# A change to a kernel

A Trainium2 kernel in Tile for eight cores. Each change is traced through the code before it is run; then its result is given, and at the end why.

## The inputs

From the reference program:

~~~python
D_MODEL = 1024
BATCH = 1
SEQ = 512
DEPTH = 2
HEAD_DIM = 64
BLOCK = 128
A_GROUPS = ((128, 1), (512, 4), (2048, 16))
A_HEADS = 8
A_TOTAL_HEADS = len(A_GROUPS) * A_HEADS
B_Q_HEADS = 8
B_KV_HEADS = 2
B_WINDOW = 128
C_HEADS = 8
C_Q_RANK = 256
C_KV_RANK = 128
C_NOPE = 64
C_ROPE = 32
C_V = 64
ROPE_BASE = 10000.0
REL_BUCKETS = 32
REL_MAX_DIST = 2048
N_REL_HEADS = A_TOTAL_HEADS + B_Q_HEADS
N_BRANCH = 3
BRANCH_WIDTH = 512
D_FF = 2816
CONV_WIDTH = 3
ALPHA = (2 * DEPTH) ** 0.25
BETA = (8 * DEPTH) ** -0.25
LN_EPS = 1e-5
RMS_EPS = 1e-6
NEG = -1e30
A_QKV_COLS = len(A_GROUPS) * 3 * A_HEADS * HEAD_DIM
B_Q_COLS = B_Q_HEADS * HEAD_DIM
B_KV_COLS = 2 * B_KV_HEADS * HEAD_DIM
C_DQ_COLS = C_Q_RANK
C_DKV_COLS = C_KV_RANK + C_ROPE
GATE_COLS = N_BRANCH * D_MODEL
D_IN = IN_SPLITS[-1] + GATE_COLS
kernel_name = "hybrid_dilated_swa_mla_convglu_block"
_drawn_inputs = setup_float32
def setup_float32(seed: int = 0) -> dict:
    key = jax.random.key(0)
    ks = jax.random.split(key, 20)
    f32 = jnp.float32
    nrm = lambda k, shape, scale: jax.random.normal(k, shape, f32) * scale
    return {
        'x': jax.random.normal(ks[0], (BATCH, SEQ, D_MODEL), f32),
        'rel_table': nrm(ks[1], (REL_BUCKETS, N_REL_HEADS), 0.2),
        'w_in': nrm(ks[2], (DEPTH, D_MODEL, D_IN), D_MODEL ** -0.5),
        'b_gate': nrm(ks[3], (DEPTH, GATE_COLS), 0.01),
        'sinks': nrm(ks[4], (DEPTH, B_Q_HEADS), 0.5),
        'q_norm_g': 1.0 + nrm(ks[5], (DEPTH, C_Q_RANK), 0.05),
        'kv_norm_g': 1.0 + nrm(ks[6], (DEPTH, C_KV_RANK), 0.05),
        'w_uq': nrm(ks[7], (DEPTH, C_Q_RANK, C_HEADS * (C_NOPE + C_ROPE)), C_Q_RANK ** -0.5),
        'w_ukv': nrm(ks[8], (DEPTH, C_KV_RANK, C_HEADS * (C_NOPE + C_V)), C_KV_RANK ** -0.5),
        'w_branch': nrm(ks[9], (DEPTH, N_BRANCH, BRANCH_WIDTH, D_MODEL), BRANCH_WIDTH ** -0.5 * BETA),
        'w_out': nrm(ks[10], (DEPTH, D_MODEL, D_MODEL), D_MODEL ** -0.5 * BETA),
        'ln1_g': 1.0 + nrm(ks[11], (DEPTH, D_MODEL), 0.05),
        'ln1_b': nrm(ks[12], (DEPTH, D_MODEL), 0.01),
        'w_ffn_up': nrm(ks[13], (DEPTH, D_MODEL, 2 * D_FF), D_MODEL ** -0.5),
        'conv_w': nrm(ks[14], (DEPTH, CONV_WIDTH, 2 * D_FF), CONV_WIDTH ** -0.5),
        'conv_b': nrm(ks[15], (DEPTH, 2 * D_FF), 0.01),
        'w_ffn_down': nrm(ks[16], (DEPTH, D_FF, D_MODEL), D_FF ** -0.5 * BETA),
        'ln2_g': 1.0 + nrm(ks[17], (DEPTH, D_MODEL), 0.05),
        'ln2_b': nrm(ks[18], (DEPTH, D_MODEL), 0.01),
    }
def setup_float32(seed=0):
    import zlib
    import numpy as np
    out = dict(_drawn_inputs(seed))
    spreads = {}
    factors = {'rel_table': 8.0,
     'b_gate': 8.0,
     'sinks': 8.0,
     'q_norm_g': 8.0,
     'kv_norm_g': 8.0,
     'w_uq': 2.96,
     'ln1_b': 3.887,
     'conv_b': 8.0,
     'ln2_b': 4.029}
    for name, (base, spread) in spreads.items():
        noise = np.random.default_rng([zlib.crc32(name.encode()), seed]).standard_normal(out[name].shape)
        drawn = base * np.exp(spread * noise) if base else spread * noise
        out[name] = __import__('jax').numpy.asarray(drawn.astype(out[name].dtype))
    for name, factor in factors.items():
        out[name] = (out[name] * factor).astype(out[name].dtype)
    return out
def setup_inputs():
    return {k: jnp.asarray(v).astype(jnp.bfloat16) for k, v in setup_float32(0).items()}
~~~

## The kernel

This version passes the check below. Parts that the changes do not touch are left out, as marked.

~~~python
import math
import ml_dtypes
import numpy as np
import concourse.bass as bass
from concourse import mybir
BF = mybir.dt.bfloat16
F32 = mybir.dt.float32
HF = mybir.dt.float16
A = mybir.AluOpType
AF = mybir.ActivationFunctionType
AX = mybir.AxisListType.X
G = [list(range(8))]
NEG = -1e30
ALPHA = 4.0 ** 0.25
# ... lines 15 to 18 left out
def _dbg(name, ap):
    pass
# ... lines 21 to 39 left out
def kernel(tc, ins, outs):
    nc = tc.nc
    bf = ml_dtypes.bfloat16
    pid = nc.partition_id()
    sync, vec, act, pool, pe = nc.sync, nc.vector, nc.scalar, nc.gpsimd, nc.tensor
# ... lines 45 to 52 left out
    L = oh_np.shape[1]
# ... lines 54 to 65 left out
    rope_q = np.concatenate([np.ones((64, 512), np.float32), np.concatenate([cos, cos], 1).T, np.concatenate([-sin, sin], 1).T], 0)
    rope_q_d = nc.inline_tensor(np.ascontiguousarray(rope_q), name="cst_rq")
    mask4_np = (p[:, None] % 4 == np.arange(4)[None, :]).astype(np.float32) / 16
    mask4_d = nc.inline_tensor(mask4_np, name="cst_m4")
    scratch = nc.dram_tensor("toep", [128, L], BF)
    with tc.sbuf_pool(name="cst", bufs=1) as cp, tc.sbuf_pool(name="wgt", bufs=1) as wp, \
            tc.sbuf_pool(name="sb", bufs=1) as sb, tc.psum_pool(name="ps", bufs=1) as pp:
# ... lines 73 to 78 stand in the diff
        cst = cp.tile([128, cst_np.shape[1]], BF, name="cst")
        sync.dma_start(out=cst[:, 0:256], in_=cst_d[:, 0:256])
        ident = cst[:, 0:128]
        ones = cst[:, 128:256]
        perm = cst[:, 256:768].rearrange("p (b i) -> p b i", b=4)
        cauT = cst[:, 768:896]
        cauQ = cst[:, 896:1024]
        negt = cst[:, 1024:1152]
        id16 = cst[:, 1152:1280]
        inv_n = cp.tile([128, 1], BF, name="inv_n")[:]
        vec.memset(inv_n, 1.0 / 1024.0)
        xnat = sb.tile([128, 4, 1024], BF, name="xnat", tag="P")
        for tb in range(4):
            sync.dma_start(out=xnat[:, tb, :], in_=ins["x"][0, 128 * tb:128 * tb + 128, :])
        turn = [None]
        def ld(**kw):
            d = sync.dma_start(**kw)
            if turn[0] is not None:
                after(d, turn[0])
        def load_c(l):
            t = wp.tile([128, 8, 416], BF, name="w_c")
            src = ins["w_in"][l, :, 5376:5792].rearrange("(k p) n -> p k n", p=128)
            for h in range(2):
                ld(out=t[:, 4 * h:4 * h + 4, :], in_=src[:, 4 * h:4 * h + 4, :])
            return t
        def load_in(l):
            src = ins["w_in"][l].rearrange("(k p) n -> p k n", p=128)
            a = lambda g, w: g * 1536 + w * 512 + pid * 64
            bq = 4608 + pid * 64
            bk = 5120 + (pid // 4) * 64
            bv = 5248 + (pid // 4) * 64
# ... lines 110 to 117 left out
        def load_gate(l):
            src = ins["w_in"][l].rearrange("(k p) n -> p k n", p=128)
# ... lines 120 to 125 left out
        def load_cu(l):
            wuq = wp.tile([128, 2, 128], BF, name="w_uq")
            ld(out=wuq[:, :, 0:96], in_=ins["w_uq"][l].rearrange("(k p) n -> p k n", p=128)[:, :, bass.ds(pid * 96, 96)])
            wukv = wp.tile([128, 128], BF, name="w_ukv")
            ld(out=wukv[:], in_=ins["w_ukv"][l][:, bass.ds(pid * 128, 128)])
            return wuq, wukv
        def load_br(l):
            wb = wp.tile([128, 3, 8, 128], BF, name="w_br")
            src = ins["w_branch"][l].rearrange("b (h d) n -> d b h n", d=64)
# ... lines 135 to 137 left out
            wo = wp.tile([128, 8, 128], BF, name="w_o")
            ld(out=wo[:], in_=ins["w_out"][l].rearrange("(k p) n -> p k n", p=128)[:, :, bass.ds(pid * 128, 128)])
            return wb, wo
        def load_ff(l):
            wu = wp.tile([128, 8, 704], BF, name="w_u")
            src = ins["w_ffn_up"][l].rearrange("(k p) n -> p k n", p=128)
            for h in range(2):
                ld(out=wu[:, :, 352 * h:352 * h + 352], in_=src[:, :, bass.ds(pid * 352 + 2816 * h, 352)])
            wd = wp.tile([128, 3, 1024], BF, name="w_d")
# ... lines 147 to 155 left out
        ropek = cp.tile([64, 64], F32, name="ropek")
# ... lines 157 to 161 left out
        w_c = load_c(0)
        sync.dma_start(out=cst[:, 256:1280], in_=cst_d[:, 256:1280])
        w_t = load_in(0)
# ... lines 165 to 173 left out
        nhalf = cp.tile([128, 4], F32, name="nhalf")
# ... lines 175 to 178 left out
        w_g = load_gate(0)
# ... lines 180 to 186 left out
        for l in range(2):
            for h in range(2):
                off = pid * 352 + 2816 * h
# ... lines 190 to 194 left out
        xT = sb.tile([128, 8, 512], HF, name="xT", tag="xT")
# ... lines 196 to 204 left out
        xres = sb.tile([128, 512], F32, name="xres", tag="xres")
# ... lines 206 to 208 left out
        tv = cp.tile([128, L], BF, name="tv")
        for g in range(4):
            o0, o1 = int(oh_off[g]), int(oh_off[g + 1])
            ps = psum("ps_tv", "g")
# ... lines 213 to 217 left out
        for g in range(4):
            t = cp.tile([128, widths[g]], BF, name=f"bT{g}")
            src = bass.AP(scratch[:, :].tensor, int(oh_off[g]) + 127, [[L - 1, 128], [1, widths[g]]])
            pool.dma_start(out=t[:], in_=src)
            bT.append(t)
        pm = cp.tile([128, 70], F32, name="pm")
# ... lines 224 to 234 stand in the diff
            vec.tensor_copy(pmc[:], ps[:, 0:48])
            vec.tensor_scalar(pmch[:], ps[:, 0:48], 0.5, None, op0=A.mult)
        col = lambda i: pm[:, i:i + 1]
        bQ = []
        def build_bq():
            for g in range(4):
                wide = widths[g] == 256
                t = cp.tile([128, 512 if wide else 128], BF, name=f"bQ{g}")
                ps = psum("ps_bq", "g")
                pe.matmul(ps[:, 0:128], lhsT=bT[g][:, 0:128], rhs=ident, start=True, stop=True)
                if wide:
                    pe.matmul(ps[:, 128:256], lhsT=bT[g][:, 128:256], rhs=ident, start=True, stop=True)
# ... lines 247 to 253 left out
        v0b = cp.tile([128, 4, 2, 65], HF, name="v0b")
        v12 = cp.tile([128, 4, 2, 65], HF, name="v12")
        vC = cp.tile([128, 4, 65], HF, name="vC")
        vec.memset(v0b[:], 1.0)
        vec.memset(v12[:], 1.0)
# ... lines 259 to 273 stand in the diff
            csend = sb.tile([128, 8, 64], HF, name="csend")
            pool.tensor_copy(wuq[:, :, 96:112], wuq[:, :, 80:96])
            pool.tensor_copy(wuq[:, :, 112:128], wuq[:, :, 64:80])
            with tc.collective(replica_groups=G, shared_outs=[ev_c[:]] + [o[:] for o in oev], sems=4, stream="att") as cc:
                s_c, s_o = cc.sems[0], cc.sems[1:]
# ... lines 279 to 306 stand in the diff
                act.copy(chl[:, 0, :], cn[:])
                vec.tensor_tensor(chl[:, 1, :], cn[:], chl[:, 0, :], op=A.subtract)
                ps = psum("ps_ct", "o")
                for j in range(8):
                    pe.matmul(ps[:, 64 * j:64 * j + 64], lhsT=chl[:, j // 4, 128 * (j % 4):128 * (j % 4) + 128], rhs=ident[0:64, 0:64],
                              start=(j == 0), stop=(j == 7), skip_group_check=True)
                vec.tensor_copy(csend[:].rearrange("p a b -> p (a b)"), ps[:])
                inc = cc.remote_dma_broadcast_einops(ev_c[:], csend[:], remote_sem=s_c, repeat="R p a b -> S p a R b")
                cc.wait_inc(s_c, inc, acquire=[ev_c[:]])
                _dbg(f"csend{l}", csend)
                qk = []
                for j in range(4):
# ... lines 319 to 328 stand in the diff
                    qk.append(t)
                q01, k01, q2b, k2b = qk
                xr = xT[:].rearrange("p k (i r) -> p k r i", r=4)
                ps = psum("ps_v", "g")
# ... lines 333 to 346 stand in the diff
                mod4 = lambda t, lo: t[lo:lo + 64, :].rearrange("p (i r) -> p r i", r=4)
                def s_band(q, k, lo, bq, name):
                    out = []
                    for hb in range(2):
                        ps = psum(name)
                        bias = bq[:] if hb == 0 else bq[:, 256:512].unsqueeze(1).to_broadcast([128, 2, 256])
                        pe.matmul(ps[:], lhsT=ident, rhs=bias, start=True, stop=False, skip_group_check=True)
                        for u in range(2):
                            qb = 2 * hb + u
                            lt = q[lo:lo + 64, 128 * qb:128 * qb + 128]
                            if qb == 0:
                                pe.matmul(ps[:, 128:256], lhsT=lt, rhs=k[lo:lo + 64, 0:128], start=False, stop=True, skip_group_check=True)
                            else:
                                pe.matmul(ps[:, 256 * u:256 * u + 256], lhsT=lt, rhs=k[lo:lo + 64, 128 * qb - 128:128 * qb + 128],
                                          start=False, stop=True, skip_group_check=True)
# ... lines 362 to 404 left out
                rq = sb.tile([128, 512], F32, name="rq")
# ... lines 406 to 454 left out
                def shift_a(o, kb, w):
                    o = o.rearrange("p (i r) -> p r i", r=4)
                    for r in range(4):
                        pe.matmul(o[:, r, :], lhsT=stat_bc(nA, r), rhs=id16[:, 32 * kb:32 * kb + w // 4], start=False, stop=True, skip_group_check=True)
                def shift_b(o, kb, w):
                    for u in range(w // 128):
                        pe.matmul(o[:, 128 * u:128 * u + 128], lhsT=stat_bc(mBb, kb + u), rhs=id16, start=False, stop=True, skip_group_check=True)
                if l:
                    nxt(first_p)
                p1 = p_dil(q01, k01, 64, bT[1], nA, "pt1")
                p2 = p_dil(q2b, k2b, 0, bT[2], nA, "pt2")
                p0 = p_band(q01, k01, 0, bT[0], shift_a, "pt0")
                pB = p_band(q2b, k2b, 64, bT[3], shift_b, "ptB")
                th = []
# ... lines 469 to 478 stand in the diff
                    if extra is not None:
                        vec.tensor_tensor(rl[:], po[:, :, 64], extra[:], op=A.add)
                        vec.reciprocal(rl[:], rl[:])
                    else:
                        vec.reciprocal(rl[:], po[:, :, 64])
                    on = sb.tile([128, 4, 64], HF, name=f"on{b}")
                    vec.tensor_tensor(on[:], po[:, :, 0:64], bcast(rl[:], 64), op=A.mult)
                    pt = psum("ps_ot")
                    if mod:
                        for r in range(4):
                            for h in range(2):
                                pe.matmul(pt[64 * h:64 * h + 64, 0:256].rearrange("p (i r) -> p r i", r=4)[:, r, :], lhsT=on[:, r, :],
                                          rhs=ident[:, 64 * h:64 * h + 64], start=(r == 0), stop=True, skip_group_check=True)
# ... lines 492 to 496 left out
                    inc = cc.remote_dma_broadcast_einops(oev[b][:], osend[b][:], remote_sem=s_o[b], repeat="R p f -> S p R f")
                    cc.wait_inc(s_o[b], inc, acquire=[oev[b][:]])
# ... lines 499 to 521 left out
                for qbs in ((3,), (0, 2), (1,)):
                    ps = psum("ps_sc")
                    off = 0
# ... lines 525 to 529 left out
                    off = 0
# ... lines 531 to 537 left out
                for kbs in ((0,), (1, 3), (2,)):
                    ps = psum("ps_pc")
                    t = sb.tile([128, 512], HF, name=f"pC{kbs[0]}")
                    off = 0
                    for i, kb in enumerate(kbs):
                        n = 512 - 128 * kb
                        for i2, (kk, qq) in enumerate(((kC, qC), (kCl, qC), (kC, qCl))):
                            pe.matmul(ps[:, off:off + n], lhsT=kk[:, 128 * kb:128 * kb + 128], rhs=qq[:, 128 * kb:512],
                                      start=(i == 0 and i2 == 0), stop=False, skip_group_check=True)
                        pe.matmul(ps[:, off:off + 128], lhsT=ident, rhs=cauT, start=False, stop=False, skip_group_check=True)
                        for qb in range(kb, 4):
                            c = off + 128 * (qb - kb)
                            pe.matmul(ps[:, c:c + 128], lhsT=stat_bc(nC, qb), rhs=id16, start=False, stop=True, skip_group_check=True)
                        pC[kb] = t[:, off:off + n]
                        off += n
                    act.activation(t[:, 0:off], ps[:, 0:off], AF.Exp, scale=C_SCALE)
                ps = psum("ps_o", "o")
                po = ps[:, 0:260].rearrange("p (b e) -> p b e", b=4)
                for qb in range(4):
                    for kb in range(qb + 1):
# ... lines 558 to 563 stand in the diff
                for R in range(8):
                    for h in range(2):
                        pe.matmul(pss[h][:, 0:256], lhsT=wb[64 * h:64 * h + 64, b, R, :], rhs=oev[b][64 * h:64 * h + 64, R, :],
                                  start=(R == 0), stop=(R == 7))
                t = sb.tile([128, 512], HF, name=f"prod{b}")
                for h in range(2):
                    vec.scalar_tensor_tensor(t[:, 256 * h:256 * h + 256], th[b][:, 256 * h:256 * h + 256], 1.0, pss[h][:, 0:256], op0=A.add, op1=A.mult)
                if b == 1:
                    vec.tensor_tensor(t[:], t[:], pr_[0][:], op=A.add)
                pr_.append(t)
            mev = [sb.tile([128, 8, 256], HF, name=f"mev{h}") for h in range(2)]
            ms = sb.tile([128, 512], HF, name="ms")
            with tc.collective(replica_groups=G, shared_outs=[m[:] for m in mev], sems=2, stream="mrg") as cc:
                for h in range(2):
                    sl = slice(256 * h, 256 * h + 256)
                    vec.tensor_tensor(ms[:, sl], pr_[2][:, sl], pr_[1][:, sl], op=A.add)
# ... lines 580 to 637 stand in the diff
                for h in range(2):
                    sl = slice(256 * h, 256 * h + 256)
                    for m in range(8):
                        ps = psum("ps_d")
                        for j in range(3):
                            pe.matmul(ps[:, 0:256], lhsT=wd[0:ms_[j], j, 128 * m:128 * m + 128], rhs=hT[j][0:ms_[j], sl], start=(j == 0), stop=(j == 2))
                        if m % 2:
                            vec.tensor_copy(P[h][:, m, :], ps[:, 0:256])
                        else:
# ... lines 647 to 727 stand in the diff
            if W1:
# ... lines 729 to 752 stand in the diff
~~~

## The check

Each version is built for the chip and then run in the instruction-level simulator with its race detector on. The run must end, and the outputs must be finite and agree with the reference within bounds. A version can fail by a data race, a semaphore race, a deadlock, NaN or inf, wrong values, a read of memory that it has not written, or a refusal by the build. The simulator fills memory that was never written with NaN and refuses most reads of bytes that still belong to an earlier tile. Tile gives a tile its slot at its first write; tiles of one tag take their slots in the order in which the code first writes them, while other ready work may be reordered; a deadlock over slots is found when the kernel is built.

## Change 1, to the kernel above

~~~diff
--- before.py
+++ after.py
@@ -73,6 +73,8 @@
         BUFS = {"a": 5, "o": 1, "g": 2}
         def psum(name, tag="a"):
             return pp.tile([128, 512], F32, name=name, tag=tag, bufs=BUFS[tag])
+        def bcast(ap2, n):
+            return ap2.unsqueeze(2).to_broadcast([ap2.shape[0], ap2.shape[1], n])
         def after(dma, ins):
             tc.add_manual_dep(dma.ins, ins.ins.name,
                               mybir.DependencyInfo(mybir.DependencyClass.Sync, mybir.DependencyReason.DATA), reason="load turn")
@@ -224,11 +226,40 @@
         pmc = cp.tile([128, 48], F32, name="pmc")
         pmh = cp.tile([128, 6], F32, name="pmh")
         pmch = cp.tile([128, 48], F32, name="pmch")
+        pmb = cp.tile([128, 64], BF, name="pmb")
+        vgb = cp.tile([128, 2, 16, 2], BF, name="vgb")
+        dgc = [cp.tile([128, 2, 9, 128], HF, name=f"dgc{l}") for l in range(2)]
+        dgL = cp.tile([128, 8, 128], HF, name="dgL")
+        gbrow = cp.tile([2, 1024], BF, name="gbrow")
+        sync.dma_start(out=gbrow[0:1, :], in_=ins["ln2_g"][1].unsqueeze(0))
+        sync.dma_start(out=gbrow[1:2, :], in_=ins["ln2_b"][1].unsqueeze(0))
+        U = [cp.tile([128, 2, 514], HF, name=f"U{j}") for j in range(3)]
+        for u_ in U:
+            pool.memset(u_[:, :, 0:2], 0.0)
+        def diag(eng, l, hf):
+            c0 = 12 * (2 * l + hf)
+            eng.tensor_tensor(dgc[l][:, hf, :, :], ident.unsqueeze(1).to_broadcast([128, 9, 128]),
+                              bcast((pmch if hf else pmc)[:, c0:c0 + 9], 128), op=A.mult)
+        def scale_w(eng, dst, src, gi, k0, k1):
+            n = src.shape[2]
+            eng.tensor_tensor(dst[:, k0:k1, :], src[:, k0:k1, :], bcast(pmb[:, gi + k0:gi + k1], n), op=A.mult)
+        def corr_rows(dst, l, which, parts):
+            ps = psum("ps_cr", "g")
+            off = 0
+            for w, c0, c1 in parts:
+                for k in range(8):
+                    pe.matmul(ps[0:2, off:off + c1 - c0], lhsT=vgb[:, which, 8 * l + k, :], rhs=w[:, k, c0:c1],
+                              start=(k == 0), stop=(k == 7), skip_group_check=True)
+                off += c1 - c0
+            act.copy(dst, ps[0:2, 0:off])
         def params_a():
             ps = psum("ps_pm", "g")
             pe.matmul(ps[:, 0:70], lhsT=prA[:], rhs=ident[0:70, 0:70], start=True, stop=True)
             vec.tensor_copy(pm[:], ps[:, 0:70])
             vec.tensor_scalar(pmh[:], ps[:, 64:70], 0.5, None, op0=A.mult)
+            vec.tensor_copy(pmb[:], ps[:, 0:64])
+            vec.tensor_copy(vgb[:, :, :, 0], pmb[:].rearrange("p (w s k) -> p w s k", w=2, s=2)[:, :, 0, :])
+            vec.tensor_copy(vgb[:, :, :, 1], pmb[:].rearrange("p (w s k) -> p w s k", w=2, s=2)[:, :, 1, :])
         def params_b():
             ps = psum("ps_pm", "g")
             pe.matmul(ps[:, 0:48], lhsT=prB[:], rhs=ident[0:48, 0:48], start=True, stop=True)
@@ -259,15 +290,17 @@
         vec.memset(vC[:], 1.0)
         cn = cp.tile([64, 512], F32, name="cn")
         vec.memset(cn[:], 0.0)
-        def bcast(ap2, n):
-            return ap2.unsqueeze(2).to_broadcast([ap2.shape[0], ap2.shape[1], n])
         def stat_bc(m, j):
             return m[:, j:j + 1].to_broadcast([128, 128])
-        def layer(l, xT, xres, W, nxt):
+        def layer(l, X, W, nxt):
             if l:
-                w_c, w_t, w_g, (wuq, wukv), (wb, wo) = (W[k_] for k_ in ("c", "t", "g", "cu", "br"))
+                w_c, w_t, w_g = W["cS"], W["tS"], W["gS"]
+                (wuq, wukv), (wb, wo) = W["cu"], W["br"]
+                xT, xres, rB, rst, msr = X["y"], X["xr"], X["rB"], X["rst"], X["msr"]
+                crow = W["crow"]
             else:
                 w_c, w_t, w_g, (wuq, wukv), (wb, wo), (wu, wd) = W
+                xT, xres = X
             ev_c = sb.tile([128, 8, 8, 64], HF, name="ev_c")
             oev = [sb.tile([128, 8, 256], HF, name=f"oev{b}") for b in range(3)]
             osend = [sb.tile([128, 256], HF, name=f"osend{b}") for b in range(3)]
@@ -279,28 +312,59 @@
                 xo = sb.tile([128, 8, 64], HF, name="xo")
                 pc = psum("ps_c", "o")
                 pst_ = [psum("ps_t") for _ in range(4)] if l else [None] * 4
-                def mm_t(j, k):
-                    pe.matmul(pst_[j][:], lhsT=w_t[j][:, k, :], rhs=xT[:, k, :], start=(k == 0), stop=(k == 7))
-                for k in range(8):
-                    (pool if l else vec).tensor_copy(xo[:, k, :], xT[:, k, bass.ds(pid * 64, 64)])
-                    pe.matmul(pc[0:64, 0:416], lhsT=xo[:, k, :], rhs=w_c[:, k, :], start=(k == 0), stop=(k == 7))
-                    if l:
+                if l:
+                    for h in range(2):
+                        if h:
+                            vec.tensor_copy(xo[:], xT[:, :, bass.ds(pid * 64, 64)])
+                            own = sb.tile([2, 64], HF, name="own")
+                            vec.tensor_copy(own[:], msr[:, bass.ds(pid * 64, 64)])
+                            rown = sb.tile([1, 64], HF, name="rown")
+                            vec.tensor_copy(rown[:], rB[0:1, bass.ds(pid * 64, 64)])
+                            for k in range(8):
+                                pe.matmul(pc[0:64, 0:416], lhsT=xo[:, k, :], rhs=w_c[:, k, :], start=(k == 0), stop=False, skip_group_check=True)
+                            pe.matmul(pc[0:64, 0:416], lhsT=own[:], rhs=crow[:, 0:416], start=False, stop=True, skip_group_check=True)
+                            prm = psum("ps_rm", "g")
+                            pe.matmul(prm[0:64, 4:5], lhsT=rown[:], rhs=ones[0:1, 0:1], start=True, stop=True, skip_group_check=True)
+                            for r in range(4):
+                                pe.matmul(prm[:, r:r + 1], lhsT=rB[0:1, :].rearrange("p (i r) -> p r i", r=4)[:, r, :], rhs=ones[0:1, 0:1],
+                                          start=False, stop=True, skip_group_check=True)
+                            rm = sb.tile([128, 4], F32, name="rm")
+                            rc = sb.tile([64, 2], F32, name="rc")
+                            vec.tensor_copy(rc[:, 0:1], prm[0:64, 4:5])
+                            vec.tensor_copy(rm[:], prm[:, 0:4])
+                            vec.tensor_tensor(rc[:, 1:2], rc[:, 0:1], rc[:, 0:1], op=A.mult)
+                            rk = sb.tile([64, 64], F32, name="rk")
+                            vec.tensor_scalar(rk[:], ropek[:], rc[:, 0:1], None, op0=A.mult)
                         for j in range(4):
-                            mm_t(j, k)
+                            for k in range(8):
+                                pe.matmul(pst_[j][:, 256 * h:256 * h + 256], lhsT=w_t[j][:, k, :], rhs=xT[:, k, 256 * h:256 * h + 256],
+                                          start=(k == 0 and h == 0), stop=False, skip_group_check=True)
+                    for j in range(4):
+                        pe.matmul(pst_[j][:], lhsT=crow[:, 416 + 128 * j:544 + 128 * j], rhs=msr[:], start=False, stop=True, skip_group_check=True)
+                else:
+                    rk = ropek
+                    for k in range(8):
+                        vec.tensor_copy(xo[:, k, :], xT[:, k, bass.ds(pid * 64, 64)])
+                        pe.matmul(pc[0:64, 0:416], lhsT=xo[:, k, :], rhs=w_c[:, k, :], start=(k == 0), stop=(k == 7))
                 ps = pc
                 ss = sb.tile([64, 2], F32, name="c_ss")
                 junk = sb.tile([64, 256], BF, name="c_junk")
                 act.activation(junk[:], ps[0:64, 0:256], AF.Square, scale=1.0 / 16.0, accum_out=ss[:, 0:1])
                 act.activation(junk[:, 0:128], ps[0:64, 256:384], AF.Square, scale=128.0 ** -0.5, accum_out=ss[:, 1:2])
                 rs = sb.tile([64, 2], F32, name="c_rs")
-                vec.tensor_scalar(ss[:], ss[:], 1e-6, None, op0=A.add)
+                if l:
+                    vec.tensor_scalar(ss[:], ss[:], rc[:, 1:2], 1e-6, op0=A.mult, op1=A.add)
+                else:
+                    vec.tensor_scalar(ss[:], ss[:], 1e-6, None, op0=A.add)
                 pool.tensor_tensor(rs[:], ss[:], nhalf[0:64, 0:2], op=A.pow)
+                if l:
+                    vec.tensor_scalar(rs[:], rs[:], rc[:, 0:1], None, op0=A.mult)
                 vec.scalar_tensor_tensor(cn[:, 0:256], ps[0:64, 0:256], rs[:, 0:1], gqk[:, l, 0:256], op0=A.mult, op1=A.mult)
                 vec.scalar_tensor_tensor(cn[:, 256:384], ps[0:64, 256:384], rs[:, 1:2], gqk[:, l, 256:384], op0=A.mult, op1=A.mult)
                 kr = sb.tile([64, 2, 32], F32, name="c_kr")
-                vec.tensor_tensor(kr[:, 0, :], ps[0:64, 384:416], ropek[:, 0:32], op=A.mult)
-                vec.tensor_tensor(kr[:, 1, 0:16], ps[0:64, 400:416], ropek[:, 32:48], op=A.mult)
-                vec.tensor_tensor(kr[:, 1, 16:32], ps[0:64, 384:400], ropek[:, 48:64], op=A.mult)
+                vec.tensor_tensor(kr[:, 0, :], ps[0:64, 384:416], rk[:, 0:32], op=A.mult)
+                vec.tensor_tensor(kr[:, 1, 0:16], ps[0:64, 400:416], rk[:, 32:48], op=A.mult)
+                vec.tensor_tensor(kr[:, 1, 16:32], ps[0:64, 384:400], rk[:, 48:64], op=A.mult)
                 vec.tensor_tensor(cn[:, 448:480], kr[:, 0, :], kr[:, 1, :], op=A.add)
                 vec.tensor_copy(cn[:, 480:512], cn[:, 448:480])
                 chl = sb.tile([64, 2, 512], HF, name="chl")
@@ -319,10 +383,12 @@
                     if not l:
                         pst_[j] = psum("ps_t")
                         for k in range(8):
-                            mm_t(j, k)
+                            pe.matmul(pst_[j][:], lhsT=w_t[j][:, k, :], rhs=xT[:, k, :], start=(k == 0), stop=(k == 7))
                     ps = pst_[j]
                     t = sb.tile([128, 512], HF, name=f"qk{j}")
-                    if j % 2 == 0:
+                    if l:
+                        vec.scalar_tensor_tensor(t[:], ps[:], 1.0 if j % 2 else 0.125, rB[:], op0=A.mult, op1=A.mult)
+                    elif j % 2 == 0:
                         act.activation(t[:], ps[:], AF.Copy, scale=0.125)
                     else:
                         vec.tensor_copy(t[:], ps[:])
@@ -333,14 +399,27 @@
                 for tb in range(4):
                     for k in range(8):
                         pe.matmul(ps[:, 128 * tb:128 * tb + 128], lhsT=xT[:, k, 128 * tb:128 * tb + 128], rhs=w_t[4][:, k, :],
-                                  start=(k == 0), stop=(k == 7))
-                vec.tensor_copy(v0b[:, :, :, 0:64], ps[:].rearrange("p (t w d) -> p t w d", t=4, w=2))
+                                  start=(k == 0), stop=(k == 7 and not l))
+                    if l:
+                        pe.matmul(ps[:, 128 * tb:128 * tb + 128], lhsT=msr[:, 128 * tb:128 * tb + 128], rhs=crow[:, 928:1056], start=False, stop=True)
+                vps = ps[:].rearrange("p (t w d) -> p t w d", t=4, w=2)
+                if l:
+                    vec.tensor_tensor(v0b[:, :, :, 0:64], vps, rst[:].unsqueeze(2).unsqueeze(3).to_broadcast([128, 4, 2, 64]), op=A.mult)
+                else:
+                    vec.tensor_copy(v0b[:, :, :, 0:64], vps)
                 ps = psum("ps_v", "g")
                 for r in range(4):
                     for k in range(8):
                         pe.matmul(ps[:, 128 * r:128 * r + 128], lhsT=xr[:, k, r, :], rhs=w_t[5][:, k, :],
-                                  start=(k == 0), stop=(k == 7))
-                act.copy(v12[:, :, :, 0:64], ps[:].rearrange("p (t w d) -> p t w d", t=4, w=2))
+                                  start=(k == 0), stop=(k == 7 and not l))
+                    if l:
+                        pe.matmul(ps[:, 128 * r:128 * r + 128], lhsT=msr[:].rearrange("p (i r) -> p r i", r=4)[:, r, :], rhs=crow[:, 1056:1184],
+                                  start=False, stop=True)
+                vps = ps[:].rearrange("p (t w d) -> p t w d", t=4, w=2)
+                if l:
+                    vec.tensor_tensor(v12[:, :, :, 0:64], vps, rm[:].unsqueeze(2).unsqueeze(3).to_broadcast([128, 4, 2, 64]), op=A.mult)
+                else:
+                    act.copy(v12[:, :, :, 0:64], vps)
                 if not l:
                     build_bq()
                     params_a()
@@ -469,10 +548,27 @@
                 for b in range(3):
                     ps = psum("ps_g", "g")
                     for k in range(8):
-                        pe.matmul(ps[:], lhsT=w_g[b][:, k, :], rhs=xT[:, k, :], start=(k == 0), stop=(k == 7))
+                        pe.matmul(ps[:], lhsT=w_g[b][:, k, :], rhs=xT[:, k, :], start=(k == 0), stop=(k == 7 and not l))
                     t = sb.tile([128, 512], HF, name=f"th{b}")
-                    act.activation(t[:], ps[:], AF.Tanh, scale=0.5, bias=pmh[:, 3 * l + b:3 * l + b + 1])
+                    gsrc = ps
+                    if l:
+                        pe.matmul(ps[:], lhsT=crow[:, 1184 + 128 * b:1312 + 128 * b], rhs=msr[:], start=False, stop=True)
+                        gsrc = t
+                        vec.tensor_tensor(t[:], ps[:], rB[:], op=A.mult)
+                    act.activation(t[:], gsrc[:], AF.Tanh, scale=0.5, bias=pmh[:, 3 * l + b:3 * l + b + 1])
                     th.append(t)
+                if l:
+                    wu, wd = W["ff"]
+                    diag(pool, 1, 0)
+                    diag(pool, 1, 1)
+                    pool.tensor_tensor(dgL[:], ident.unsqueeze(1).to_broadcast([128, 8, 128]), bcast(pmb[:, 40:48], 128), op=A.mult)
+                else:
+                    params_b()
+                    diag(pool, 0, 0)
+                    diag(vec, 0, 1)
+                wuS = wp.tile([128, 8, 704], HF, name="wuS")
+                for q_ in range(2):
+                    scale_w(pool, wuS, wu, 8 * l, 2 * q_, 2 * q_ + 2)
                 def finish(ps, extra, b, mod):
                     po = ps[:, 0:260].rearrange("p (b e) -> p b e", b=4)
                     rl = sb.tile([128, 4], F32, name=f"rl{b}")
@@ -558,6 +654,9 @@
                         c = 128 * (qb - kb)
                         pe.matmul(po[:, qb, :], lhsT=pC[kb][:, c:c + 128], rhs=vC[:, kb, :], start=(qb == 0 and kb == 0), stop=True, skip_group_check=True)
                 finish(ps, None, 2, False)
+            crow_u = wp.tile([2, 704], HF, name="crow_u")
+            for hf in range(2):
+                corr_rows(crow_u[:, 352 * hf:352 * hf + 352], l, 0, [(wu, 352 * hf, 352 * hf + 352)])
             pr_ = []
             for b in range(3):
                 pss = [psum("ps_b") for _ in range(2)]
@@ -580,58 +679,61 @@
                     inc = cc.remote_dma_broadcast_einops(mev[h][:], ms[:, sl], remote_sem=cc.sems[h], repeat="R p f -> S p R f")
                     cc.wait_inc(cc.sems[h], inc, acquire=[mev[h][:]])
             _dbg(f"ms{l}", ms)
+            for q_ in range(2):
+                scale_w(vec, wuS, wu, 8 * l, 4 + 2 * q_, 6 + 2 * q_)
             def mix(h, ps):
                 for k in range(8):
                     pe.matmul(ps[:, 0:256], lhsT=wo[:, k, :], rhs=mev[h][:, k, :], start=(k == 0), stop=(k == 7))
-            x1T, x1 = norm(l, 0, mix, xres, 2.0 * ALPHA, 4e-5)
-            _dbg(f"x1T{l}", x1T)
-            if l:
-                wu, wd = W["ff"]
+            N1 = norm(l, 0, mix, xres, 2.0 * ALPHA, 4e-5)
             ms_ = (128, 128, 96)
             hT = [sb.tile([128, 512], HF, name=f"hT{j}") for j in range(3)]
             up = {}
-            def mm_u(j, hf, k):
-                c0, m = 352 * hf + 128 * j, ms_[j]
-                return pe.matmul(up[j, hf][0:m, :], lhsT=wu[:, k, c0:c0 + m], rhs=x1T[:, k, :], start=(k == 0), stop=(k == 7))
-            def conv(j, hf, t, c0, c1):
-                m, ps, pc_ = ms_[j], up[j, hf], (pmch if hf else pmc)
-                cw = lambda tap: pc_[0:m, 12 * (2 * l + hf) + 3 * tap + j:12 * (2 * l + hf) + 3 * tap + j + 1]
-                act.activation(t[0:m, c0:c1], ps[0:m, c0:c1], AF.Identity, scale=cw(2), bias=cw(3))
-                for tap, d in ((1, 1), (0, 2)):
-                    a = max(c0, d)
-                    vec.scalar_tensor_tensor(t[0:m, a:c1], ps[0:m, a - d:c1 - d], cw(tap), t[0:m, a:c1], op0=A.mult, op1=A.add)
-            def glu(j, cv, c0, c1):
+            y1, rB1, msr1 = N1["y"], N1["rB"], N1["msr"]
+            def mains(j, h):
                 m = ms_[j]
-                tg = sb.tile([128, 512], HF, name="tg", tag=f"tg{j % 2}")
-                act.activation(tg[0:m, c0:c1], cv[0][0:m, c0:c1], AF.Tanh, scale=0.5)
-                vec.tensor_tensor(cv[1][0:m, c0:c1], cv[0][0:m, c0:c1], cv[1][0:m, c0:c1], op=A.mult)
-                vec.scalar_tensor_tensor(hT[j][0:m, c0:c1], tg[0:m, c0:c1], 1.0, cv[1][0:m, c0:c1], op0=A.add, op1=A.mult)
-            if not l:
-                params_b()
-            for hf in range(2):
-                up[0, hf] = psum("ps_u")
-            first_u = None
-            for k in range(8):
+                ps = up[j, h] = psum("ps_u")
+                first = None
                 for hf in range(2):
-                    i_ = mm_u(0, hf, k)
-                    first_u = first_u or i_
-            for j in (1, 2):
-                for hf in (1, 0):
-                    up[j, hf] = psum("ps_u")
+                    c0 = 352 * hf + 128 * j
                     for k in range(8):
-                        mm_u(j, hf, k)
-            for j in range(2):
-                cv = [sb.tile([128, 512], HF, name=f"cv{hf}", tag=f"cv{hf}{j}") for hf in range(2)]
+                        i_ = pe.matmul(ps[0:m, 256 * hf:256 * hf + 256], lhsT=wuS[:, k, c0:c0 + m], rhs=y1[:, k, 256 * h:256 * h + 256],
+                                       start=(hf == 0 and k == 0), stop=False, skip_group_check=True)
+                        first = first or i_
                 for hf in range(2):
-                    conv(j, hf, cv[hf], 0, 512)
-                glu(j, cv, 0, 512)
-            cv = [sb.tile([128, 512], HF, name=f"cv{hf}", tag=f"cv{hf}0") for hf in range(2)]
-            conv(2, 1, cv[1], 0, 512)
-            for h in range(2):
-                conv(2, 0, cv[0], 256 * h, 256 * h + 256)
-                glu(2, cv, 256 * h, 256 * h + 256)
+                    c0 = 352 * hf + 128 * j
+                    pe.matmul(ps[0:m, 256 * hf:256 * hf + 256], lhsT=crow_u[:, c0:c0 + m], rhs=msr1[:, 256 * h:256 * h + 256],
+                              start=False, stop=True, skip_group_check=True)
+                vec.tensor_tensor(U[j][0:m, :, 2 + 256 * h:258 + 256 * h], ps[0:m, :].rearrange("p (a t) -> p a t", a=2),
+                                  rB1[0:m, 256 * h:256 * h + 256].unsqueeze(1).to_broadcast([m, 2, 256]), op=A.mult)
+                return first
+            def conv_glu(j, h):
+                m = ms_[j]
+                ps = psum("ps_k", "g")
+                for hf in range(2):
+                    for tap in range(3):
+                        c0 = 256 * h + tap
+                        pe.matmul(ps[0:m, 256 * hf:256 * hf + 256], lhsT=dgc[l][0:m, hf, 3 * tap + j, 0:m], rhs=U[j][0:m, hf, c0:c0 + 256],
+                                  start=(hf == 0 and tap == 0), stop=(tap == 2), skip_group_check=True)
+                bg, bv = 24 * l + 9 + j, 24 * l + 21 + j
+                tg = sb.tile([128, 256], HF, name="tg", tag=f"tg{(j + h) % 2}")
+                gg = sb.tile([128, 256], HF, name="gg", tag=f"gg{(j + h) % 2}")
+                act.activation(tg[0:m, :], ps[0:m, 0:256], AF.Tanh, scale=0.5, bias=pmch[0:m, bg:bg + 1])
+                act.activation(gg[0:m, :], ps[0:m, 0:256], AF.Identity, bias=pmc[0:m, bg:bg + 1])
+                vec.scalar_tensor_tensor(gg[0:m, :], tg[0:m, :], 1.0, gg[0:m, :], op0=A.add, op1=A.mult)
+                vec.scalar_tensor_tensor(hT[j][0:m, 256 * h:256 * h + 256], ps[0:m, 256:512], pmch[0:m, bv:bv + 1], gg[0:m, :], op0=A.add, op1=A.mult)
+            for j in range(3):
+                mains(j, 0)
+            first_u = mains(0, 1)
+            conv_glu(0, 0)
+            mains(1, 1)
+            conv_glu(1, 0)
+            mains(2, 1)
+            for j, h in ((2, 0), (0, 1), (1, 1), (2, 1)):
+                conv_glu(j, h)
             if l == 0:
                 nxt(first_u)
+                for j in range(4):
+                    scale_w(pool, W1["tS"][j], W1["t"][j], 32, 0, 8)
             dev = [sb.tile([128, 8, 256], HF, name=f"dev{h}") for h in range(2)]
             P = [sb.tile([128, 8, 256], HF, name=f"P{h}", tag=f"oev{h}") for h in range(2)]
             with tc.collective(replica_groups=G, shared_outs=[d[:] for d in dev], sems=2, stream="dwn") as cc:
@@ -647,81 +749,94 @@
                             act.copy(P[h][:, m, :], ps[:, 0:256])
                     inc = cc.remote_dma_broadcast_einops(dev[h][:], P[h][:], remote_sem=cc.sems[h], rearrange="R p S f -> S p R f")
                     cc.wait_inc(cc.sems[h], inc, acquire=[dev[h][:]])
+            if l == 0:
+                for h in range(2):
+                    scale_w(vec, W1["cS"], W1["c"], 32, 4 * h, 4 * h + 4)
+                for j in (4, 5):
+                    scale_w(vec, W1["tS"][j], W1["t"][j], 32, 0, 8)
+                cr = W1["crow"]
+                corr_rows(cr[:, 0:416], 0, 1, [(W1["c"], 0, 416)])
+                corr_rows(cr[:, 416:928], 0, 1, [(w, 0, 128) for w in W1["t"][0:4]])
+                corr_rows(cr[:, 928:1440], 0, 1, [(w, 0, 128) for w in W1["t"][4:6] + W1["g"][0:2]])
+                corr_rows(cr[:, 1440:1568], 0, 1, [(W1["g"][2], 0, 128)])
             def down(h, ps):
                 for k in range(8):
                     pe.matmul(ps[:, 0:256], lhsT=ident, rhs=dev[h][:, k, :], start=(k == 0), stop=(k == 7))
-            return norm(l, 1, down, x1, ALPHA, 1e-5)
+            N2 = norm(l, 1, down, N1["xr"], ALPHA, 1e-5)
+            if l == 0:
+                for b in range(3):
+                    scale_w(pool, W1["gS"][b], W1["g"][b], 32, 0, 8)
+            return N2
         def norm(l, which, part, xres, alpha, eps):
-            yev = sb.tile([128, 8, 512], HF, name="yev")
-            stev = sb.tile([128, 8, 8], F32, name="stev")
+            last = l == 1 and which == 1
+            yev = sb.tile([128, 8, 512], HF, name=f"yev{which}")
+            stev = [sb.tile([128, 8, 4], F32, name=f"stev{h}") for h in range(2)]
             yb = sb.tile([128, 512], HF, name="yb")
             sq = sb.tile([128, 512], BF, name="sq")
-            st = sb.tile([128, 8], F32, name="st")
-            def send_y(h):
-                sl = slice(256 * h, 256 * h + 256)
-                inc = cc.remote_dma_broadcast_einops(yev[:, :, sl], yb[:, sl], remote_sem=cc.sems[h], repeat="R p f -> S p R f")
-                cc.wait_inc(cc.sems[h], inc, acquire=[yev[:, :, sl]])
-            with tc.collective(replica_groups=G, shared_outs=[yev[:], stev[:]], sems=3, stream=f"ln{which}") as cc:
-                pst = psum("ps_st", "o")
+            with tc.collective(replica_groups=G, shared_outs=[yev[:], stev[0][:], stev[1][:]], sems=4, stream=f"ln{which}") as cc:
                 for h in range(2):
                     sl = slice(256 * h, 256 * h + 256)
                     ps = psum("ps_y")
                     part(h, ps)
                     vec.scalar_tensor_tensor(yb[:, sl], xres[:, sl], alpha, ps[:, 0:256], op0=A.mult, op1=A.add)
+                    inc = cc.remote_dma_broadcast_einops(yev[:, :, sl], yb[:, sl], remote_sem=cc.sems[h], repeat="R p f -> S p R f")
+                    cc.wait_inc(cc.sems[h], inc, acquire=[yev[:, :, sl]])
                     act.activation(sq[:, sl], yb[:, sl], AF.Square)
+                    pst = psum("ps_st", "o")
                     for u in range(2):
                         tb = 2 * h + u
-                        pe.matmul(pst[:, tb:tb + 1], lhsT=yb[:, 128 * tb:128 * tb + 128], rhs=inv_n, start=(tb == 0), stop=True, skip_group_check=True)
-                        pe.matmul(pst[:, 4 + tb:5 + tb], lhsT=sq[:, 128 * tb:128 * tb + 128], rhs=inv_n, start=False, stop=True, skip_group_check=True)
-                    if h == 0:
-                        send_y(0)
-                vec.tensor_copy(st[:], pst[:, 0:8])
-                inc = cc.remote_dma_broadcast_einops(stev[:], st[:], remote_sem=cc.sems[2], repeat="R p f -> S p R f")
-                cc.wait_inc(cc.sems[2], inc, acquire=[stev[:]])
-                send_y(1)
-            tot = sb.tile([128, 8], F32, name="tot")
-            vec.tensor_reduce(tot[:], stev[:].rearrange("p r c -> p c r"), axis=AX, op=A.add)
-            mu = sb.tile([128, 4], HF, name="mu")
-            vec.tensor_copy(mu[:], tot[:, 0:4])
-            var = sb.tile([128, 4], F32, name="var")
-            vec.tensor_tensor(var[:], tot[:, 0:4], tot[:, 0:4], op=A.mult)
-            vec.tensor_tensor(var[:], tot[:, 4:8], var[:], op=A.subtract)
-            vec.tensor_scalar(var[:], var[:], 0.0, eps, op0=A.max, op1=A.add)
-            rstd = sb.tile([128, 4], HF, name="rstd")
-            pool.tensor_tensor(rstd[:], var[:], nhalf[:], op=A.pow)
-            psM = psum("ps_bm", "g")
-            for j in range(4):
-                pe.matmul(psM[:, 128 * j:128 * j + 128], lhsT=stat_bc(mu, j), rhs=ident, start=(j == 0), stop=True, skip_group_check=True)
-            muB = sb.tile([128, 512], HF, name="muB")
-            act.copy(muB[:], psM[:])
-            psR = psum("ps_br", "g")
-            for j in range(4):
-                pe.matmul(psR[:, 128 * j:128 * j + 128], lhsT=stat_bc(rstd, j), rhs=ident, start=(j == 0), stop=True, skip_group_check=True)
-            rB = sb.tile([128, 512], HF, name="rB")
-            act.copy(rB[:, 0:256], psR[:, 0:256])
-            vec.tensor_copy(rB[:, 256:512], psR[:, 256:512])
-            last = l == 1 and which == 1
-            gi, bi = 32 * which + 8 * l, 32 * which + 16 + 8 * l
-            xo = sb.tile([128, 8, 512], HF, name="xn", tag="xT" if which else "x1T")
-            for k in range(8):
-                vec.tensor_tensor(yev[:, k, :], yev[:, k, :], muB[:], op=A.subtract)
-            for k in range(8):
-                vec.tensor_tensor(yev[:, k, :], yev[:, k, :], rB[:], op=A.mult)
-                if k % 3 == 2:
-                    vec.tensor_scalar(xo[:, k, :], yev[:, k, :], col(gi + k), col(bi + k), op0=A.mult, op1=A.add)
-                else:
-                    act.activation(xo[:, k, :], yev[:, k, :], AF.Identity, scale=col(gi + k), bias=col(bi + k))
+                        pe.matmul(pst[:, u:u + 1], lhsT=yb[:, 128 * tb:128 * tb + 128], rhs=inv_n, start=(u == 0), stop=True, skip_group_check=True)
+                    for u in range(2):
+                        tb = 2 * h + u
+                        pe.matmul(pst[:, 2 + u:3 + u], lhsT=sq[:, 128 * tb:128 * tb + 128], rhs=inv_n, start=False, stop=True, skip_group_check=True)
+                    st = sb.tile([128, 4], F32, name=f"st{h}")
+                    vec.tensor_copy(st[:], pst[:, 0:4])
+                    inc = cc.remote_dma_broadcast_einops(stev[h][:], st[:], remote_sem=cc.sems[2 + h], repeat="R p f -> S p R f")
+                    cc.wait_inc(cc.sems[2 + h], inc, acquire=[stev[h][:]])
+            rB = sb.tile([128, 512], HF, name=f"rB{which}")
+            nmuB = sb.tile([128, 512], HF, name="nmuB")
+            rst = sb.tile([128, 4], F32, name=f"rst{which}")
+            msr = sb.tile([2, 512], HF, name=f"msr{which}")
+            for h in range(2):
+                sl = slice(256 * h, 256 * h + 256)
+                tot = sb.tile([128, 4], F32, name=f"tot{h}")
+                vec.tensor_reduce(tot[:], stev[h][:].rearrange("p r c -> p c r"), axis=AX, op=A.add)
+                var = sb.tile([128, 2], F32, name=f"var{h}")
+                vec.tensor_tensor(var[:], tot[:, 0:2], tot[:, 0:2], op=A.mult)
+                vec.tensor_tensor(var[:], tot[:, 2:4], var[:], op=A.subtract)
+                vec.tensor_scalar(var[:], var[:], 0.0, eps, op0=A.max, op1=A.add)
+                msd = sb.tile([128, 2, 2], HF, name=f"msd{h}")
+                vec.tensor_scalar(msd[:, :, 0], tot[:, 0:2], -1.0, None, op0=A.mult)
+                rh = sb.tile([128, 2], HF, name=f"rh{h}")
+                pool.tensor_tensor(rh[:], var[:], nhalf[:, 0:2], op=A.pow)
+                vec.tensor_tensor(msd[:, :, 1], var[:], rh[:], op=A.mult)
+                vec.tensor_copy(rst[:, 2 * h:2 * h + 2], rh[:])
+                psr = psum("ps_row", "o")
+                for u in range(2):
+                    pe.matmul(psr[0:2, 128 * u:128 * u + 128], lhsT=msd[:, u, :], rhs=ident, start=(u == 0), stop=True, skip_group_check=True)
+                vec.tensor_copy(msr[:, sl], psr[0:2, 0:256])
+                if last:
+                    continue
+                psb = psum("ps_bm", "g")
+                for u in range(2):
+                    pe.matmul(psb[:, 128 * u:128 * u + 128], lhsT=stat_bc(rh, u), rhs=ident, start=(u == 0), stop=True, skip_group_check=True)
+                act.copy(rB[:, sl], psb[:, 0:256])
+                for u in range(2):
+                    pe.matmul(psb[:, 256 + 128 * u:384 + 128 * u], lhsT=msd[:, u, 0:1].to_broadcast([128, 128]), rhs=ident,
+                              start=False, stop=True, skip_group_check=True)
+                act.copy(nmuB[:, sl], psb[:, 256:512])
             xr = None
             if not last:
+                gi, bi = 32 * which + 8 * l, 32 * which + 16 + 8 * l
                 gb = sb.tile([128, 2], F32, name="gb")
                 pool.tensor_copy(gb[:, 0:1], pm[:, bass.ds(pid + gi, 1)])
                 pool.tensor_copy(gb[:, 1:2], pm[:, bass.ds(pid + bi, 1)])
                 xr = sb.tile([128, 512], F32, name="xr", tag="xres" if which else "x1r")
                 tt = sb.tile([128, 512], F32, name="xrt")
-                pool.tensor_tensor(tt[:], yb[:], muB[:], op=A.subtract)
+                pool.tensor_tensor(tt[:], yb[:], nmuB[:], op=A.add)
                 pool.tensor_tensor(tt[:], tt[:], rB[:], op=A.mult)
                 pool.tensor_scalar(xr[:], tt[:], gb[:, 0:1], gb[:, 1:2], op0=A.mult, op1=A.add)
-            return xo, xr
+            return dict(y=yev, xr=xr, rB=rB, rst=rst, msr=msr)
         W = (w_c, w_t, w_g, w_cu, w_br, w_ff)
         W1 = {}
         def load_mid(ins_):
@@ -729,24 +844,29 @@
                 return
             turn[0] = ins_
             W1["c"], W1["t"], W1["g"], W1["cu"], W1["br"] = load_c(1), load_in(1), load_gate(1), load_cu(1), load_br(1)
+            W1["cS"] = wp.tile([128, 8, 416], HF, name="w_cS")
+            W1["tS"] = [wp.tile([128, 8, 128], HF, name=f"w_tS{j}") for j in range(6)]
+            W1["gS"] = [wp.tile([128, 8, 128], HF, name=f"w_gS{b}") for b in range(3)]
+            W1["crow"] = wp.tile([2, 1568], HF, name="crow")
         def load_late(ins_):
             if "ff" in W1:
                 return
             turn[0] = ins_
             W1["ff"] = load_ff(1)
-        xT, xres = layer(0, xT, xres, W, load_mid)
-        _dbg("x2T0", xT)
-        xT, xres = layer(1, xT, xres, W1, load_late)
-        _dbg("x2T1", xT)
+        N = layer(0, (xT, xres), W, load_mid)
+        N = layer(1, N, W1, load_late)
         on = sb.tile([128, 4, 1024], BF, name="xout", tag="P")
         for tb in range(4):
             for hf in range(2):
                 ps = psum("ps_f")
                 for k in range(4):
-                    pe.matmul(ps[:, 128 * k:128 * k + 128], lhsT=xT[:, 4 * hf + k, 128 * tb:128 * tb + 128], rhs=ident,
-                              start=(k == 0), stop=True, skip_group_check=True)
+                    pe.matmul(ps[:, 128 * k:128 * k + 128], lhsT=N["y"][:, 4 * hf + k, 128 * tb:128 * tb + 128], rhs=dgL[:, 4 * hf + k, :],
+                              start=(k == 0), stop=False, skip_group_check=True)
+                pe.matmul(ps[:], lhsT=N["msr"][:, 128 * tb:128 * tb + 128], rhs=gbrow[:, 512 * hf:512 * hf + 512],
+                          start=False, stop=True, skip_group_check=True)
+                o_, r_ = on[:, tb, 512 * hf:512 * hf + 512], N["rst"][:, tb:tb + 1]
                 if hf:
-                    vec.tensor_copy(on[:, tb, 512 * hf:512 * hf + 512], ps[:])
+                    vec.tensor_scalar(o_, ps[:], r_, None, op0=A.mult)
                 else:
-                    act.copy(on[:, tb, 512 * hf:512 * hf + 512], ps[:])
+                    act.activation(o_, ps[:], AF.Copy, scale=r_)
             sync.dma_start(out=outs[0][0, 128 * tb:128 * tb + 128, :], in_=on[:, tb, :])
~~~

### Trace

1. The diff, in order.
 - `bcast` moves up.
 - New constants: `pmb`, `vgb`, `dgc`, `dgL`, `gbrow`, `U`. New helpers: `diag`, `scale_w`, `corr_rows`. `params_a` also fills `pmb` and `vgb`.
 - `layer` takes `X`, a dict in layer 1, and layer 1 takes scaled weights `cS`, `tS`, `gS` and `crow`.
 - Projections: layer 1 runs `pst_` in two halves, with correction rows and a new tile `prm` (tag "g") giving `rm`, `rc` and `rk`.
 - q/k, v and gate evacuations multiply by rstd.
 - `wuS` and `crow_u` are added. `mains`/`conv_glu` replace the convolution on VectorE.
 - Layer 0 builds the scaled weights and `crow`.
 - `norm` now returns raw `yev` and row statistics, with `st`/`stev` per half (four semaphores).
 - The final output uses `dgL`, `gbrow` and `rst`.

2. Is the algebra of the folded norm right? `vgb` holds column 0 = g and column 1 = b, by the split "(w s k)" with s of 2 and k of 16. This agrees with `gi = 32*which + 8*l` and `bi = gi + 16`. Thus row 0 of `crow` is the sum of g·W and row 1 the sum of b·W. `msd[:, :, 0]` is -mean and `msd[:, :, 1]` is var·rstd, the deviation. `msr` takes them as rows 0 and 1. The product y·gW - mean·gW + std·bW, times rstd, is the normalised result.

3. Do the `crow` slices agree? Written: 0:416, 416:928 (t0..t3), 928:1440 (t4, t5, g0, g1), 1440:1568 (g2). Read: `416 + 128 * j`, `928:1056`, `1056:1184`, `1184 + 128 * b`, with b=2 ending at 1568. The widest `corr_rows` call uses 4·128 = 512 columns, one bank. Each part restarts with `start=(k == 0)`, clearing bits but not data, and earlier parts are already complete. The slices match.

4. Are the new names written before use? `pmb` and `vgb` come from `params_a()`, which stands before the gates. `params_b()` precedes `diag(pool, 0, 0)`. `W["ff"]` is read after `nxt(first_p)` in layer 1. `W1["tS"]` exists after `nxt(first_u)`. `prB`'s fill is among left-out lines; `conv_glu` reads `dgc` only at `[0:m, ..., 0:m]`.

5. `U`: columns 0:2 are cleared, and half h writes 2+256h to 258+256h. Reads for h=0 span 0..257, all from `mains(j, 0)` and the clear. For h=1, tap 2, they end at 514, the tile's width. Tap 2 meets the current token, as in the old code.

6. PSUM for `pst_`: `start=(k == 0 and h == 0)` writes columns 0:256 on 128 partitions. The Trainium skill's PSUM page says the first matmul clears bits over the whole 2 KiB bank for each quadrant it writes, so columns 256:512 are clear on all four quadrants. At h=1, k=0 with start False they overwrite, and k=1..7 add. The bank is good. `mains` does the same on [0:m] in both halves, with the same m, so the covered quadrants agree.

7. `prm` is different. The first write is `pe.matmul(prm[0:64, 4:5], lhsT=rown[:], ..., start=True, ...)`. `rown` is [1, 64], so M = 64: the written quadrants are partitions 0-31 and 32-63. The next four are `pe.matmul(prm[:, r:r + 1], lhsT=rB[0:1, :]...[:, r, :], ..., start=False, ...)` with M = 128, over all four quadrants. Does anything clear the bits for partitions 64-127, columns 0..3? The cleared zone is the bank by the quadrants written, hence only partitions 0-63. No other matmul with start touches `prm`.

8. What are those bits at that moment? Tag "g" has 2 slots. The last "g" tiles before `prm` are layer 0's second norm: `psb` for h=0 and h=1, both on 128 partitions. In each, `start=(u == 0)` clears the bank, and the matmuls then set the bits of columns 0:512 on all quadrants. Whichever slot `prm` receives, the bits of columns 0..3 at partitions 64-127 are set, over `psb`'s rstd values. Nothing between (`scale_w` for `gS` on GpSimd, the first `pst_` matmuls, `pc`) touches a bank of tag "g".

9. So for r = 0..3 the partitions 0-63 overwrite, while 64-127 add the new rstd to an earlier tile's number: the matmul takes in bytes of `prm` which this tile never wrote. Had they merely been summed, `vec.tensor_copy(rm[:], prm[:, 0:4])` would hold about twice the rstd for i = 64..127, and `v12` would carry it for half the keys in layer 1. The add is certain on every schedule. Existing code avoids this: in `finish`, `pt[64 * h:64 * h + 64, ...]` has `start=(r == 0)` for each h, so each pair of quadrants has its own clear.

10. Remaining PSUM. `pst` per half: `start=(u == 0)`, M = 128 for all four. `psr`: M = 2 throughout. `psb`: M = 128 throughout. `ps_f`: start with M = 128, and the `msr` row also has M = 128. `pc`: M = 64 throughout. No second instance.

11. Slots and semaphores. "o" has one buffer: `pst` is copied to `st` before its successor, and `psr` is copied to `msr`. `pc` is read before `ps_ct`, which needs `chl`. No cycle. `cc.sems[h]` and `cc.sems[2 + h]` are four distinct semaphores against `sems=4`, each with one send and one wait. `yev0` and `yev1` are separate, and the later write to `yev1` comes after layer 1's reads, which feed it.

12. Operand legality: the GpSimd additions (`diag`, `scale_w`, `tt`) use SBUF only; VectorE instructions reading `ps` take one PSUM tensor. The SBUF total cannot be formed, because many tiles are left out.

13. Weighing: the fault in `prm` is certain and comes at the start of layer 1. The accumulation takes in bytes that still hold `psb`'s data, which a simulator that refuses reads of an earlier tile's bytes should stop at. If the accumulate is not counted as a read, doubled values reach the output and the comparison should fail. The forecast is the stale read, with wrong values as the alternative.

Verdict before the run: it reads memory that it has not written, or goes out of bounds (chance of passing: 5 in 100).

### Result

The version was refused by the build.

~~~text
ValueError: Not enough space for pool "sb" with 121.46875 kb per partition, max_allocated=0 in MemoryType.SB. There was 76.09375 kb per partition left
Pool allocated at kernel.py:72
~~~

## Trying a fix

The build wants 121.46875 KB for pool "sb" and finds 76.09375 KB left after "cst" and "wgt": 46464 bytes short. The change adds per partition 40896 bytes to "wgt" (`wuS` 11264, `w_tS` 12288, `w_cS` 6656, `w_gS` 6144, `crow` 3136, `crow_u` 1408) and about 19.7 KB to "cst". A repair can overlay tiles whose lives do not meet: `yev1` on the first `xT`, `yev0` on `ev_c`, `dev` on `mev` (24576 bytes); `tS` 0 to 3 in the idle slot "P" (8192); `cS` and `tS` 4, 5 in the slot of `wuS` (10752); one `dgc` slot (4608). That is 48128 bytes. Steps 7 to 9 hold: `prm` also needs its clearing matmul on all 128 partitions first.

~~~diff
--- before.py
+++ after.py
@@ -229,5 +229,5 @@
         pmb = cp.tile([128, 64], BF, name="pmb")
         vgb = cp.tile([128, 2, 16, 2], BF, name="vgb")
-        dgc = [cp.tile([128, 2, 9, 128], HF, name=f"dgc{l}") for l in range(2)]
+        dgc = {}
         dgL = cp.tile([128, 8, 128], HF, name="dgL")
         gbrow = cp.tile([2, 1024], BF, name="gbrow")
@@ -239,4 +239,6 @@
         def diag(eng, l, hf):
             c0 = 12 * (2 * l + hf)
+            if l not in dgc:
+                dgc[l] = cp.tile([128, 2, 9, 128], HF, name="dgc")
             eng.tensor_tensor(dgc[l][:, hf, :, :], ident.unsqueeze(1).to_broadcast([128, 9, 128]),
                               bcast((pmch if hf else pmc)[:, c0:c0 + 9], 128), op=A.mult)
@@ -325,8 +327,8 @@
                             pe.matmul(pc[0:64, 0:416], lhsT=own[:], rhs=crow[:, 0:416], start=False, stop=True, skip_group_check=True)
                             prm = psum("ps_rm", "g")
-                            pe.matmul(prm[0:64, 4:5], lhsT=rown[:], rhs=ones[0:1, 0:1], start=True, stop=True, skip_group_check=True)
                             for r in range(4):
                                 pe.matmul(prm[:, r:r + 1], lhsT=rB[0:1, :].rearrange("p (i r) -> p r i", r=4)[:, r, :], rhs=ones[0:1, 0:1],
-                                          start=False, stop=True, skip_group_check=True)
+                                          start=(r == 0), stop=True, skip_group_check=True)
+                            pe.matmul(prm[0:64, 4:5], lhsT=rown[:], rhs=ones[0:1, 0:1], start=False, stop=True, skip_group_check=True)
                             rm = sb.tile([128, 4], F32, name="rm")
                             rc = sb.tile([64, 2], F32, name="rc")
@@ -735,5 +737,5 @@
                 for j in range(4):
                     scale_w(pool, W1["tS"][j], W1["t"][j], 32, 0, 8)
-            dev = [sb.tile([128, 8, 256], HF, name=f"dev{h}") for h in range(2)]
+            dev = [sb.tile([128, 8, 256], HF, name=f"dev{h}", tag=f"mev{h}") for h in range(2)]
             P = [sb.tile([128, 8, 256], HF, name=f"P{h}", tag=f"oev{h}") for h in range(2)]
             with tc.collective(replica_groups=G, shared_outs=[d[:] for d in dev], sems=2, stream="dwn") as cc:
@@ -770,5 +772,5 @@
         def norm(l, which, part, xres, alpha, eps):
             last = l == 1 and which == 1
-            yev = sb.tile([128, 8, 512], HF, name=f"yev{which}")
+            yev = sb.tile([128, 8, 512], HF, name=f"yev{which}", tag="xT" if which else "ev_c")
             stev = [sb.tile([128, 8, 4], F32, name=f"stev{h}") for h in range(2)]
             yb = sb.tile([128, 512], HF, name="yb")
@@ -845,6 +847,9 @@
             turn[0] = ins_
             W1["c"], W1["t"], W1["g"], W1["cu"], W1["br"] = load_c(1), load_in(1), load_gate(1), load_cu(1), load_br(1)
-            W1["cS"] = wp.tile([128, 8, 416], HF, name="w_cS")
-            W1["tS"] = [wp.tile([128, 8, 128], HF, name=f"w_tS{j}") for j in range(6)]
+            pack = wp.tile([128, 5376], HF, name="w_pack", tag="wuS")
+            tsa = sb.tile([128, 4, 8, 128], HF, name="w_tSa", tag="P")
+            W1["cS"] = pack[:, 0:3328].rearrange("p (k n) -> p k n", k=8)
+            W1["tS"] = [tsa[:, j, :, :] for j in range(4)]
+            W1["tS"] += [pack[:, 3328 + 1024 * j:4352 + 1024 * j].rearrange("p (k n) -> p k n", k=8) for j in range(2)]
             W1["gS"] = [wp.tile([128, 8, 128], HF, name=f"w_gS{b}") for b in range(3)]
             W1["crow"] = wp.tile([2, 1568], HF, name="crow")
~~~

The pools before "sb" give back 23552 bytes and "sb" itself shrinks by 24576, so about 99.09 KB stand against 97.47 KB, 1664 bytes to spare. Each overlaid tile is first written after the last read of its predecessor in code order, so no slot cycle is seen. The risks are left-out tiles that already share a tag, receive buffers meeting tiles of another stream, and faults never reached by the refused build. The last weighs most. Chance of passing: 66 in 100.

The patched version passed the check.

The run confirms that the overlays free enough space and that the program passes in the simulator; the patched version was not run on a chip. The patch cures the shortage, because the tiles really share slots, and keeps the folded norm. The sharing adds orders: for one, layer 1's `wuS` waits for the last reads of `cS` and `tS` 4 and 5. One number in the text before the patch needs a correction: the tiles added to "cst" come to 19,736 bytes, which is 19.3 KB in the unit of the message and not 19.7. The `prm` hunk was not tested alone.

## Why change 1 failed

The deciding rule comes from the message: the pools share one partition budget, and "sb" gets what the others leave. Before the change the other two pools were about 59 KiB smaller, so about 135 KiB would have been left. "sb" itself hardly grew: `yev0` and `yev1` replace `yev` and the `x1T` tile, and the `cv` tiles go.

For `prm`, the rule is the one in step 6: a starting matmul clears bits only in the quadrants that it writes.

On a chip. The build refuses this version, so no program exists and nothing reaches a chip.

The trace in hindsight. Step 12 went wrong: "The SBUF total cannot be formed, because many tiles are left out." A lower bound was enough, and step 1 had already listed the new tiles without sizing them. The printed tiles come to about 111 KiB in "sb", 90 KiB in "wgt" (taking each unscaled `w_t` and `w_g` at its scaled copy's shape) and, without `tv`, `bT` and `bQ`, 27 KiB in "cst", roughly 228 KiB. The Trainium skill's SBUF page gives about 208 KiB usable per partition. Step 13 then ranked a fault at run time first, though the build comes earlier.

The second fault, `prm` in steps 7 to 9, was not run. By the skill's PSUM page it stands: the starting matmul on `prm[0:64, 4:5]` leaves partitions 64-127 with old bits, so the sums there likely take in `psb` values. Whether the checker would call that a stale read or wrong values is not shown. The patched version lacks it: the 128-partition matmul now has `start=(r == 0)`, and column 4 follows without a start.

To carry over. When a change adds SBUF tiles with slots of their own, first add up their bytes per partition, times the buffers of each tag. Then add up the printed tiles of all SBUF pools that are open at the same time, counting tiles that share a tag once at the largest size. Even if some tiles are left out, this is a lower bound to set against the usable SBUF.
